# A change to a kernel

A Trainium2 kernel in raw Bass. Each change is traced through the code before it is run; then its result is given, and at the end why.

## The inputs

From the reference program:

~~~python
D_MODEL = 1024
BATCH = 1
SEQ = 512
DEPTH = 1
CHUNK = 64
PLE_DIM = 256
SG_BLOCK = 128
SG_GROUPS = 4
SG_WIDTH = 512
SG_GROUP_CH = SG_WIDTH // SG_GROUPS
SB_HEADS = 8
SB_HEAD_DIM = 64
SB_WIDTH = SB_HEADS * SB_HEAD_DIM
SB_QBLOCK = 128
IN_SIZES = (SG_WIDTH, SG_WIDTH, SB_WIDTH, SB_WIDTH, SB_WIDTH, D_MODEL, D_MODEL)
IN_PROJ_WIDTH = 2 * SG_WIDTH + 3 * SB_WIDTH + 2 * D_MODEL
IN_SPLITS = (SG_WIDTH, 2 * SG_WIDTH, 2 * SG_WIDTH + SB_WIDTH, 2 * SG_WIDTH + 2 * SB_WIDTH,
             2 * SG_WIDTH + 3 * SB_WIDTH, 2 * SG_WIDTH + 3 * SB_WIDTH + D_MODEL)
N_EXPERTS = 64
N_GROUPS = 8
TOPK_GROUPS = 4
TOP_K = 8
EXPERT_FF = 256
SHARED_FF = 256
ROUTED_SCALE = 2.5
MOE_BLOCK = 128
LN_EPS = 1e-5
DEEPNORM_ALPHA = (2.0 * DEPTH) ** 0.25
DEEPNORM_BETA = (8.0 * DEPTH) ** -0.25
kernel_name = "hybrid_sgmlp_stickbreak_moe_deepnorm"
_drawn_inputs = setup_inputs
def setup_inputs(seed: int = 0) -> dict:
    key = jax.random.key(seed)
    ks = jax.random.split(key, 26)
    L = DEPTH
    D = D_MODEL
    def nrm(k, shape, scale):
        return jax.random.normal(k, shape, jnp.float32) * scale
    return {
        "x": nrm(ks[0], (BATCH, SEQ, D), 1.0),
        "p": nrm(ks[1], (DEPTH, BATCH, SEQ, PLE_DIM), 1.0),
        "ln_in_g": 1.0 + nrm(ks[2], (D,), 0.02),
        "ln_in_b": nrm(ks[3], (D,), 0.02),
        "w_in": nrm(ks[4], (L, D, IN_PROJ_WIDTH), D ** -0.5),
        "sg_ln_g": 1.0 + nrm(ks[5], (L, SG_WIDTH), 0.02),
        "sg_ln_b": nrm(ks[6], (L, SG_WIDTH), 0.02),
        "sg_w_s": nrm(ks[7], (L, SG_GROUPS, SG_BLOCK, SG_BLOCK), SG_BLOCK ** -0.5),
        "sg_b_s": 1.0 + nrm(ks[8], (L, SG_GROUPS, SG_BLOCK), 0.1),
        "w_branch_a": nrm(ks[9], (L, SG_WIDTH, D), SG_WIDTH ** -0.5),
        "w_branch_b": nrm(ks[10], (L, SB_WIDTH, D), SB_WIDTH ** -0.5),
        "w_out": nrm(ks[11], (L, D, D), D ** -0.5 * DEEPNORM_BETA),
        "ln1_g": 1.0 + nrm(ks[12], (L, D), 0.02),
        "ln1_b": nrm(ks[13], (L, D), 0.02),
        "router_w": nrm(ks[14], (L, D, N_EXPERTS), D ** -0.5),
        "router_bias": nrm(ks[15], (L, N_EXPERTS), 0.01),
        "moe_w_gate": nrm(ks[16], (L, N_EXPERTS, D, EXPERT_FF), D ** -0.5),
        "moe_w_up": nrm(ks[17], (L, N_EXPERTS, D, EXPERT_FF), D ** -0.5),
        "moe_w_down": nrm(ks[18], (L, N_EXPERTS, EXPERT_FF, D), EXPERT_FF ** -0.5 * DEEPNORM_BETA),
        "sh_w_gate": nrm(ks[19], (L, D, SHARED_FF), D ** -0.5),
        "sh_w_up": nrm(ks[20], (L, D, SHARED_FF), D ** -0.5),
        "sh_w_down": nrm(ks[21], (L, SHARED_FF, D), SHARED_FF ** -0.5 * DEEPNORM_BETA),
        "ple_w_proj": nrm(ks[22], (L, PLE_DIM, D), PLE_DIM ** -0.5 * DEEPNORM_BETA),
        "ple_w_gate": nrm(ks[23], (L, D, D), D ** -0.5),
        "ln2_g": 1.0 + nrm(ks[24], (L, D), 0.02),
        "ln2_b": nrm(ks[25], (L, D), 0.02),
    }
def setup_inputs(seed=0):
    import zlib
    import numpy as np
    out = dict(_drawn_inputs(seed))
    spreads = {}
    factors = {'sg_ln_g': 3.49, 'sg_ln_b': 3.434, 'ln2_g': 2.854, 'ln2_b': 2.807}
    for name, (base, spread) in spreads.items():
        noise = np.random.default_rng([zlib.crc32(name.encode()), seed]).standard_normal(out[name].shape)
        drawn = base * np.exp(spread * noise) if base else spread * noise
        out[name] = __import__('jax').numpy.asarray(drawn.astype(out[name].dtype))
    for name, factor in factors.items():
        out[name] = (out[name] * factor).astype(out[name].dtype)
    return out
~~~

## The kernel

This version passes the check below. Parts that the changes do not touch are left out, as marked.

~~~python
from contextlib import ExitStack
import concourse.bass as bass
from concourse import mybir
P = 128
D = 1024
SEQ = 512
NT = SEQ // P
KD = D // P
SG = 512
SGG = 4
HEADS = 8
HD = 64
NE = 64
# ... lines 14 to 34 left out
class Memory:
    def __init__(self, nc, base, cap):
# ... lines 37 to 41 left out
        self.act_hi = at("act_hi", [P, KD, SEQ], F32R, 80)
        self.act_lo = at("act_lo", [P, KD, SEQ], F32R, 96)
# ... lines 44 to 54 left out
        self.ln_b = at("ln_b", [P, D], F32, 172)
# ... lines 56 to 65 left out
        self.ident = at("ident", [P, P], F32, 201)
# ... lines 67 to 74 left out
        self.rstd = at("rstd", [P, NT, 1], F32, 205.625)
        self.nmr = at("nmr", [P, NT, 1], F32, 205.75)
        self.eps = at("eps", [P, 1], F32, 206.125)
        self.peak = at("peak", [P, 1], F32, 205.875)
        self.peak_i = at("peak_i", [P, 1], I32, 206)
# ... lines 80 to 83 left out
        self.acc = at("acc_rows", [P, 2, D], F32, 144)
# ... lines 85 to 118 left out
        self.pT = at("pT", [P, 2, SEQ], F32, 116)
        self.p_w = at("p_w", [P, HC], F32, 120)
        self.gate_out = at("gate_out", [P, 2, 512], F32, 112)
        self.pp = at("pp", [P, NT, D], F32, 0)
        self.x_odd = [at(f"x_odd{i}", [P, 2, D], F32, kib) for i, kib in enumerate((144, 176))]
        self.ple_raw = [at(f"ple_raw{i}", [P, HC], F32, kib)[:] for i, kib in enumerate((128, 136, 184, 192))]
def make_constants(nc, m):
    with nc.semaphore("base_set") as base_set, nc.Block() as block:
        @block.gpsimd
        def _(pool):
# ... lines 129 to 153 left out
class NormSemaphores:
    def __init__(self, nc, ctx):
        def sem(name):
            return ctx.enter_context(nc.semaphore(f"norm_{name}"))
        self.rows_in = [sem(f"rows_in{t}") for t in range(NT)]
        self.affine_in, self.rows_out = sem("affine_in"), sem("rows_out")
        self.moments, self.rooted, self.stats_done = sem("moments"), sem("rooted"), sem("stats_done")
        self.scaled, self.gained, self.normed, self.turned = sem("scaled"), sem("gained"), sem("normed"), sem("turned")
        self.hi_done, self.lo_done, self.chain = sem("hi_done"), sem("lo_done"), sem("chain")
        self.norms = 0
        self.links = 0
class RowNorm:
    def __init__(self, nc, m, ps, s, banks=(0,)):
        self.nc, self.m, self.ps, self.s, self.banks = nc, m, ps, s, banks
        self.before = s.norms * NT
        self.affine_count = 32 * (s.norms + 1)
        s.norms += 1
    def load_affine(self, sp, gain, bias):
        sp.dma_start(self.m.ln_g[:], gain.partition_broadcast(P)).then_inc(self.s.affine_in, 16)
        sp.dma_start(self.m.ln_b[:], bias.partition_broadcast(P)).then_inc(self.s.affine_in, 16)
    def store(self, sp, t, rows):
        sp.wait_ge(self.s.normed, self.before + t + 1)
        sp.dma_start(rows[t * P:(t + 1) * P, :], self.m.x[:, t]).then_inc(self.s.rows_out, 16)
    def stored(self, sp):
        sp.wait_ge(self.s.rows_out, 16 * (self.before + NT))
# ... lines 179 to 182 left out
    def statistics(self, dve, t):
        nc, m = self.nc, self.m
        nc.vector.bn_stats(m.stats[:, t, 0], m.x[:, t, 0:512])
        self.chained(dve, nc.vector.bn_stats(m.stats[:, t, 1], m.x[:, t, 512:D]))
        nc.vector.bn_aggr(m.mv[:, t], m.stats[:, t]).then_inc(self.s.moments, 1)
    def deviate(self, act, t):
        act.wait_ge(self.s.moments, self.before + t + 1)
        deviation(self.nc, self.m, t).then_inc(self.s.rooted, 1)
    def finish(self, dve, t):
        dve.wait_ge(self.s.rooted, self.before + t + 1)
        scale_and_shift(self.nc, self.m, lambda ins: self.chained(dve, ins), t).then_inc(self.s.stats_done, 1)
    def centre(self, act, t):
        m = self.m
        act.wait_ge(self.s.stats_done, self.before + t + 1)
        self.nc.scalar.activation(m.x[:, t], m.x[:, t], ACT.Identity, bias=m.nmr[:, t],
                                  scale=m.rstd[:, t]).then_inc(self.s.scaled, 1)
    def gain(self, dve, t):
        m = self.m
        if t == 0:
# ... lines 202 to 213 stand in the diff
    def turn(self, pe, t):
        b = self.banks[t % len(self.banks)]
        pe.wait_ge(self.s.normed, self.before + t + 1)
        if t >= len(self.banks):
            pe.wait_ge(self.s.lo_done, self.before + t + 1 - len(self.banks))
        for k in range(KD):
            last = self.nc.tensor.transpose(self.ps[:, b + k // 4, (k % 4) * P:(k % 4 + 1) * P],
                                            self.m.x[:, t, k::KD], self.m.ident[:])
        last.then_inc(self.s.turned, 1)
    def high_part(self, act, t):
        act.wait_ge(self.s.turned, self.before + t + 1)
        self.nc.scalar.activation(self.m.act_hi[:, :, t * P:(t + 1) * P], self.view(t),
                                  ACT.Copy).then_inc(self.s.hi_done, 1)
    def low_part(self, dve, t):
        m = self.m
        dve.wait_ge(self.s.hi_done, self.before + t + 1)
        self.nc.vector.tensor_tensor(m.act_lo[:, :, t * P:(t + 1) * P], self.view(t),
                                     m.act_hi[:, :, t * P:(t + 1) * P].bitcast(F32),
                                     ALU.subtract).then_inc(self.s.lo_done, 1)
def input_norm_block(nc, m, ps, s, a, h0, ring):
    norm = RowNorm(nc, m, ps, s, banks=(0, 2))
    with nc.Block() as block:
        @block.sync
        def _(sp):
# ... lines 238 to 249 left out
        def _(dve):
# ... lines 251 to 260 left out
        def _(act):
            for t in range(NT + 1):
                if t < NT:
                    norm.deviate(act, t)
                    norm.centre(act, t)
                if t >= 1:
                    norm.high_part(act, t - 1)
                if t in (1, 2):
                    ring.split_hi(act, t - 1)
        @block.gpsimd
        def _(pool):
            for t in range(NT):
                norm.shift(pool, t)
                if t in (1, 2):
                    ring.split_lo(pool, t - 1, nc.gpsimd)
        @block.tensor
        def _(pe):
            for t in range(NT):
                norm.turn(pe, t)
# ... lines 280 to 297 left out
class WeightRing:
    def __init__(self, nc, m, ctx, tag, pieces, raw):
        self.nc, self.m, self.pieces, self.raw = nc, m, pieces, raw
        self.slots = len(raw)
        self.loaded = [ctx.enter_context(nc.semaphore(f"{tag}_loaded{i}")) for i in range(self.slots)]
        self.hi_split = ctx.enter_context(nc.semaphore(f"{tag}_hi_split"))
        self.lo_split = ctx.enter_context(nc.semaphore(f"{tag}_lo_split"))
        self.freed = {}
    def load(self, sp, i):
# ... lines 307 to 317 left out
    def split_hi(self, act, i):
        act.wait_ge(self.loaded[i % self.slots], self.loads_of(i))
        if i >= NSPLIT:
            act.wait_ge(*self.freed[i - NSPLIT])
        self.nc.scalar.activation(self.m.w_hi[:, i % NSPLIT], self.raw[i % self.slots],
                                  ACT.Copy).then_inc(self.hi_split, 1)
    def split_lo(self, eng, i, unit=None):
        eng.wait_ge(self.hi_split, i + 1)
        (unit or self.nc.vector).tensor_tensor(self.m.w_lo[:, i % NSPLIT], self.raw[i % self.slots],
                                     self.m.w_hi[:, i % NSPLIT].bitcast(F32),
                                     ALU.subtract).then_inc(self.lo_split, 1)
    def ready(self, pe, i):
        pe.wait_ge(self.lo_split, i + 1)
    def hi(self, i):
        return self.m.w_hi[:, i % NSPLIT].rearrange("p (k n) -> p k n", n=512)
    def lo(self, i):
        return self.m.w_lo[:, i % NSPLIT].rearrange("p (k n) -> p k n", n=512)
def product3(nc, out, x_hi, x_lo, w_hi, w_lo, first, last):
    nc.tensor.matmul(out, x_hi, w_hi, start=first, stop=False)
    nc.tensor.matmul(out, x_hi, w_lo, start=False, stop=False)
    return nc.tensor.matmul(out, x_lo, w_hi, start=False, stop=last)
def mix_block(nc, m, ps, a, ring):
    MAIN, SIDE, Z, TURN, YB = (0, 1), 2, (3, 4), (5, 6), 7
    NA = NT * HEADS
    with ExitStack() as ctx:
        def sem(name):
            return ctx.enter_context(nc.semaphore(f"mix_{name}"))
# ... lines 345 to 355 left out
        gate_sum, branch_sum, gate_ready, merged = sem("gate_sum"), sem("branch_sum"), sem("gate_ready"), sem("merged")
# ... lines 357 to 362 left out
        block = ctx.enter_context(nc.Block())
# ... lines 364 to 368 left out
        def _(sp):
# ... lines 370 to 377 left out
        def _(pe):
# ... lines 379 to 383 left out
            def rows_unit(u, c, t):
                unit_start(u)
                for half in range(2):
# ... lines 387 to 389 left out
                    for k in range(4):
                        kk = 4 * half + k
# ... lines 392 to 397 left out
            def features_unit(u, c, f):
                unit_start(u)
                for half in range(2):
# ... lines 401 to 403 left out
                    cols = slice(f * P, (f + 1) * P)
                    for k in range(4):
                        kk = 4 * half + k
# ... lines 407 to 442 left out
            def gate_part(g, part):
# ... lines 444 to 453 left out
                for k in (2 * (part % 2), 2 * (part % 2) + 1):
                    kk = 4 * (part // 2) + k
# ... lines 456 to 489 left out
            def turn(s):
# ... lines 491 to 525 left out
        def turned_view(bank):
            return ps[:, bank].rearrange("p (k n) -> p k n", n=P)
        @block.scalar
        def _(act):
# ... lines 530 to 589 left out
        def _(dve):
# ... lines 591 to 622 left out
            for t in range(NT):
                dve.wait_ge(gated, t + 1)
                for g in range(SGG):
                    cols = slice(g * P, (g + 1) * P)
# ... lines 627 to 646 left out
            def merge(g):
                j, t = divmod(g, NT)
                cols = slice((j % 2) * 512, (j % 2 + 1) * 512)
# ... lines 650 to 684 left out
def out_block(nc, m, ps, norm_semaphores, a, h0, h1, ring):
    MAIN, TURN = (4, 5), (0, 2)
    FIRST = DENSE_PIECES - 4
    with ExitStack() as ctx:
        def sem(name):
            return ctx.enter_context(nc.semaphore(f"out_{name}"))
        rows_in, turned, hi_done, lo_done = sem("rows_in"), sem("turned"), sem("hi_done"), sem("lo_done")
        summed, added = sem("summed"), sem("added")
        for half in range(2):
            ring.freed[FIRST + half], ring.freed[FIRST + 2 + half] = (summed, 2 * NT - 1), (summed, 2 * NT)
        norm = RowNorm(nc, m, ps, norm_semaphores, banks=(6,))
        block = ctx.enter_context(nc.Block())
        def turned_view(t):
            b = TURN[t % 2]
            return ps[:, b:b + 2].rearrange("p b (k n) -> p (b k) n", n=P)
        @block.sync
        def _(sp):
# ... lines 702 to 712 left out
        def _(pe):
            def turn(t):
                if t >= 2:
                    pe.wait_ge(lo_done, t - 1)
                for k in range(KD):
                    last = nc.tensor.transpose(ps[:, TURN[t % 2] + k // 4, (k % 4) * P:(k % 4 + 1) * P],
                                               m.merged[:, t, k::KD], m.ident[:])
                last.then_inc(turned, 1)
# ... lines 721 to 743 left out
        def _(act):
            def high_part(t):
                act.wait_ge(turned, t + 1)
                nc.scalar.activation(m.act_hi[:, :, t * P:(t + 1) * P], turned_view(t), ACT.Copy).then_inc(hi_done, 1)
# ... lines 748 to 763 left out
        def _(dve):
            def low_part(t):
                dve.wait_ge(hi_done, t + 1)
                nc.vector.tensor_tensor(m.act_lo[:, :, t * P:(t + 1) * P], turned_view(t),
                                        m.act_hi[:, :, t * P:(t + 1) * P].bitcast(F32),
                                        ALU.subtract).then_inc(lo_done, 1)
# ... lines 770 to 794 left out
        def _(pool):
            for t in range(NT):
                norm.shift(pool, t)
def routing_block(nc, m, ps, a, acc_dram, acc_odd_dram, ring):
    LOGIT, MAIN, TURN, SUM, POS, ALL = 0, (1, 2), 3, (4, 5), 6, 7
    with ExitStack() as ctx:
        def sem(name):
            return ctx.enter_context(nc.semaphore(f"route_{name}"))
# ... lines 803 to 807 left out
        turned, hT_ready, summed, acc_ready = sem("turned"), sem("hT_ready"), sem("summed"), sem("acc_ready")
        acc_out = [sem("acc_out0"), sem("acc_out1")]
        chain, index_base, zeros = sem("chain"), sem("index_base"), sem("zeros")
        block = ctx.enter_context(nc.Block())
        @block.sync
        def _(sp):
# ... lines 814 to 825 left out
        def _(pool):
# ... lines 827 to 834 left out
        def _(pe):
# ... lines 836 to 879 left out
        def _(act):
# ... lines 881 to 894 left out
        def _(dve):
# ... lines 896 to 950 left out
            for t in range(NT):
                dve.wait_ge(silu_out, t + 1)
                nc.vector.tensor_tensor(m.sh_h[:, t], m.sh_h[:, t], ps[:, MAIN[t % 2], FF:2 * FF],
                                        ALU.mult).then_inc(h_ready, 1)
            for t in range(NT):
                dve.wait_ge(summed, t + 1)
                if t >= 2:
                    dve.wait_ge(acc_out[t % 2], 48)
                nc.vector.scalar_tensor_tensor(out=m.acc[:, t % 2].rearrange("p (c n) -> p c n", n=512),
                                               in0=m.x[:, t].rearrange("p (c n) -> p c n", n=512), scalar=ALPHA,
                                               in1=ps[:, SUM[0]:SUM[1] + 1], op0=ALU.mult,
                                               op1=ALU.add).then_inc(acc_ready, 1)
# ... lines 963 to 966 left out
            chained(nc.vector.tensor_reduce(m.peak[:], ps[:, ALL, 0:NE], AX, ALU.max))
            nc.vector.tensor_copy(m.peak_i[:], m.peak[:])
class Expert:
    def __init__(self, r, quad, q):
        quad, q = quad + q // 4, q % 4
        self.r, self.quad, self.q = r, quad, q
        self.e = 4 * quad + q
        self.b = q % 2
        self.it = r * NE + self.e
        self.turn4 = r * (NE // 4) + quad + 1
# ... lines 977 to 983 stand in the diff
    ROUNDS = -(-SEQ // CAP)
    QUADS = NE // 4
    w_gate, w_up, w_down = a["moe_w_gate"][0], a["moe_w_up"][0], a["moe_w_down"][0]
    with ExitStack() as ctx:
        def sem(name):
            return ctx.enter_context(nc.semaphore(f"moe_{name}"))
        gu_in = [[sem(f"gu_in{b}{half}") for half in range(2)] for b in range(2)]
        dn_in = [sem(f"dn_in{b}") for b in range(2)]
        gu_hi, gu_lo, half_used = sem("gu_hi"), sem("gu_lo"), sem("half_used")
        dn_hi, dn_lo = sem("dn_hi"), sem("dn_lo")
        hot_ready, located, found, get_ready, put_ready = (sem("hot_ready"), sem("located"), sem("found"),
                                                           sem("get_ready"), sem("put_ready"))
        got = [sem(f"got{q}") for q in range(4)]
        put = [sem("put_even"), sem("put_odd")]
        x_turned, x_hi, x_lo = sem("x_turned"), sem("x_hi"), sem("x_lo")
# ... lines 999 to 1010 stand in the diff
                step(Expert(r, 0, q), q)
            with eng.Fori(1, QUADS - 2) as quad:
                for q in range(4):
                    step(Expert(r, quad, q))
            for quad in (QUADS - 2, QUADS - 1):
                for q in range(4):
                    step(Expert(r, quad, q), 4 * (quad - QUADS) + q)
        def x_banks():
            return ps[:, XT:XT + 2, 0:4 * CAP]
        @block.sync
        def _(sp):
            def load_gate_up(x):
                for half in range(2):
                    sp.wait_ge(gu_lo, 2 * x.it + half - 4 + 1 + 2 * LEAD)
# ... lines 1025 to 1029 left out
            def load_down(x):
                sp.wait_ge(dn_lo, x.it - 2 + 1 + LEAD)
                sp.dma_start(m.dn_raw[:, x.b:x.b + 1],
                             w_down[bass.ds(x.e, 1)].rearrange("o (p j) n -> p o (j n)", p=P)) \
                  .then_inc(dn_in[x.b], 16)
            def body(r):
                load_gate_up(Expert(r, 0, 0))
                load_gate_up(Expert(r, 0, 1))
                def step(x, at=0):
                    load_down(x)
# ... lines 1040 to 1048 stand in the diff
            pe.sem_inc(gu_sum, LEAD)
            pe.sem_inc(y_sum, LEAD)
            pe.sem_inc(x_turned, LEAD4)
            def locate(x):
                pe.wait_ge(hot_ready, x.it + 1)
                pe.wait_ge(found, x.it + LEAD)
                for t in range(NT):
                    last = nc.tensor.matmul(ps[0:CAP, TAGS, 0:6], m.onehot[:, x.b, t],
# ... lines 1057 to 1059 left out
            def turn_x(x):
                pe.wait_ge(got[x.q], 16 * x.turn4)
                pe.wait_ge(x_lo, x.it + LEAD)
# ... lines 1063 to 1066 left out
            def gate_up(x, half):
                pe.wait_ge(gu_lo, 2 * x.it + half + 1 + 2 * LEAD)
                if half == 0:
                    pe.wait_ge(x_lo, x.it + 1 + LEAD)
# ... lines 1071 to 1073 left out
                for k in range(4):
                    kk = 4 * half + k
                    cols = slice(kk * CAP, (kk + 1) * CAP)
# ... lines 1077 to 1087 left out
            def down(x):
# ... lines 1089 to 1091 left out
                for c in range(2):
                    for j in range(2):
                        rows, cols = slice(j * CAP, (j + 1) * CAP), slice(j * D + c * 512, j * D + (c + 1) * 512)
# ... lines 1095 to 1097 left out
            def body(r):
# ... lines 1099 to 1107 left out
                    gate_up(x, 1)
                    if at != -1:
                        turn_x(x.next(1))
                    if at != 0:
                        down(x.next(-1))
                all_experts(pe, r, step)
# ... lines 1114 to 1119 stand in the diff
                act.wait_ge(gu_in[x.b][half], 32 * x.turn2)
                act.wait_ge(gu_sum if half else half_used, x.it - 2 + 1 + LEAD)
                nc.scalar.activation(m.w_hi[:, 2 * x.b + half], m.gu_raw[:, 2 * x.b + half],
                                     ACT.Copy).then_inc(gu_hi, 1)
            def split_down(x):
                act.wait_ge(dn_in[x.b], 16 * x.turn2)
                act.wait_ge(y_sum, x.it - 2 + 1 + LEAD)
                nc.scalar.activation(m.dn_hi[:, x.b], m.dn_raw[:, x.b], ACT.Copy).then_inc(dn_hi, 1)
            def split_x(x):
                act.wait_ge(x_turned, x.it + 1 + LEAD4)
                nc.scalar.activation(m.xgT_hi[:, x.b].rearrange("p (c n) -> p c n", c=2), x_banks(),
                                     ACT.Copy).then_inc(x_hi, 1)
            def silu(x):
                act.wait_ge(gu_sum, x.it + 1 + LEAD)
                nc.scalar.activation(m.silu[0:CAP, x.b], ps[0:CAP, GU[x.b], 0:FF], ACT.Silu).then_inc(silu_out, 1)
            def split_hT(x):
                act.wait_ge(h_turned, x.it + 1)
                nc.scalar.activation(m.hT_hi[:, x.b], ps[:, HT, 0:2 * CAP], ACT.Copy).then_inc(hT_hi, 1)
            def scale_y(x):
                act.wait_ge(y_sum, x.it + 1 + LEAD)
                act.wait_ge(put[x.b], 16 * x.turn2)
                nc.scalar.activation(m.y[x.b][0:CAP].rearrange("p (c n) -> p c n", n=512), ps[0:CAP, Y:Y + 2],
                                     ACT.Copy,
                                     scale=m.found[0:CAP, bass.ds(x.e, 1), 1:2].rearrange("p o c -> p (o c)")) \
                  .then_inc(y_ready, 1)
            def body(r):
                split(Expert(r, 0, 0), 0)
                split(Expert(r, 0, 0), 1)
                split_x(Expert(r, 0, 0))
                def step(x, at=99):
                    if at != 0:
                        split_hT(x.next(-1))
                        split_down(x.next(-1))
# ... lines 1153 to 1170 stand in the diff
                dve.wait_ge(located, x.it - 1 + LEAD)
                nc.vector.tensor_tensor(m.onehot[:, x.b],
                                        m.slots[:, bass.ds(x.r * CAP, CAP)].unsqueeze(1).to_broadcast([P, NT, CAP]),
                                        m.slot_of[:, :, bass.ds(x.e, 1)].to_broadcast([P, NT, CAP]),
                                        ALU.is_equal).then_inc(hot_ready, 1)
            def find(x):
                dve.wait_ge(located, x.it + 1 + LEAD)
                nc.vector.tensor_reduce(m.found[0:CAP, bass.ds(x.e, 1), :].rearrange("p o c -> p (o c)"),
                                        ps[0:CAP, TAGS, 0:6].rearrange("p (c x) -> p c x", x=3),
                                        AX, ALU.add).then_inc(found, 1)
                dve.wait_ge(found, x.it + 1 + LEAD)
                dve.wait_ge(x_turned, x.it - 4 + 1 + LEAD4)
                nc.vector.tensor_scalar(m.get_idx[x.q][0:CAP],
                                        m.found[0:CAP, bass.ds(x.e, 1), 0:1].rearrange("p o c -> p (o c)"),
                                        FAR, None, ALU.add).then_inc(get_ready, 1)
            def put_list(x):
                dve.wait_ge(put[x.b], 16 * x.turn2)
                nc.vector.tensor_scalar(m.put_idx[x.b][0:CAP],
                                        m.found[0:CAP, bass.ds(x.e, 1), 0:1].rearrange("p o c -> p (o c)"),
                                        FAR, None, ALU.add).then_inc(put_ready, 1)
# ... lines 1191 to 1194 left out
            def split_down(x):
                dve.wait_ge(dn_hi, x.it + 1)
                nc.vector.tensor_tensor(m.dn_lo[:, x.b], m.dn_raw[:, x.b], m.dn_hi[:, x.b].bitcast(F32),
                                        ALU.subtract).then_inc(dn_lo, 1)
# ... lines 1199 to 1203 left out
            def times_up(x):
                dve.wait_ge(silu_out, x.it + 1)
                nc.vector.tensor_tensor(m.h[0:CAP, x.b], m.silu[0:CAP, x.b], ps[0:CAP, GU[x.b], FF:2 * FF],
                                        ALU.mult).then_inc(h_ready, 1)
            def split_hT(x):
                dve.wait_ge(hT_hi, x.it + 1)
                nc.vector.tensor_tensor(m.hT_lo[:, x.b], ps[:, HT, 0:2 * CAP], m.hT_hi[:, x.b].bitcast(F32),
                                        ALU.subtract).then_inc(hT_lo, 1)
            def body(r):
# ... lines 1213 to 1216 left out
                split(Expert(r, 0, 0), 0)
                split(Expert(r, 0, 0), 1)
                split_x(Expert(r, 0, 0))
                def step(x, at=99):
                    if at != 0:
                        split_hT(x.next(-1))
                        split_down(x.next(-1))
                    if at != -1:
                        split(x.next(1), 0)
                    if not -4 <= at <= -1:
# ... lines 1227 to 1232 stand in the diff
                    put_list(x)
# ... lines 1234 to 1242 stand in the diff
            dve.sem_inc(gu_lo, 2 * LEAD)
            dve.sem_inc(dn_lo, LEAD)
# ... lines 1245 to 1251 stand in the diff
            for b in range(2):
                nc.gpsimd.dma_start(m.y[b][0:1], h1[b:b + 1]).then_inc(put[b], 16)
            for q in range(4):
                nc.gpsimd.memset(m.xg[q][:], 0.0).then_inc(cleared, 1)
            def gather(x):
                pool.wait_ge(get_ready, x.it + 1)
                pool.wait_ge(x_turned, x.it - 4 + 1 + LEAD4)
                pool.sem_inc(passed, 1)
                pool.wait_ge(cleared, 4)
                nc.gpsimd.indirect_dma_start(out=m.xg[x.q][0:CAP], out_offset=None, in_=h1,
                                             in_offset=bass.IndirectOffsetOnAxis(ap=m.get_idx[x.q][0:CAP], axis=0),
                                             bounds_check=last_token, oob_is_err=False).then_inc(got[x.q], 16)
            def scatter(x):
                pool.wait_ge(y_ready, x.it + 1 + LEAD)
                pool.wait_ge(put_ready, x.it + 1)
                pool.wait_ge(put[x.b], 16 * x.turn2)
                pool.sem_inc(passed, 1)
                pool.wait_ge(cleared, 4)
                nc.gpsimd.indirect_dma_start(out=(acc_dram, acc_odd_dram)[x.b],
                                             out_offset=bass.IndirectOffsetOnAxis(ap=m.put_idx[x.b][0:CAP], axis=0),
                                             in_=m.y[x.b][0:CAP], in_offset=None, bounds_check=last_token,
                                             oob_is_err=False, compute_op=ALU.add).then_inc(put[x.b], 16)
            def body(r):
                for q in range(4):
                    gather(Expert(r, 0, q))
                def step(x, at=99):
                    if not -4 <= at <= -1:
                        gather(x.next(4))
                    if at != 0:
                        scatter(x.next(-1))
                all_experts(pool, r, step)
                scatter(Expert(r, QUADS - 1, 3))
# ... lines 1284 to 1437 stand in the diff
    acc_dram = nc.dram_tensor("residual_rows", [SEQ, D], F32, kind="Internal").ap()
    acc_odd_dram = nc.dram_tensor("odd_rows", [SEQ, D], F32, kind="Internal").ap()
    m = Memory(nc, (nc.sbuf_base + 31) // 32 * 32, CAP)
    with ExitStack() as ctx:
# ... lines 1442 to 1455 stand in the diff
def kernel(**inputs):
    import numpy as _np
    import concourse.bacc as _bacc
    from concourse import mybir as _mybir
    from concourse.bass_utils import run_bass_kernel_spmd as _run
# ... lines 1461 to 1470 left out
~~~

## The check

Each version is built for the chip and then run in the instruction-level simulator with its race detector on. The run must end, and the outputs must be finite and agree with the reference within bounds. A version can fail by a data race, a semaphore race, a deadlock, NaN or inf, wrong values, a read of memory that it has not written, or a refusal by the build. The simulator fills memory that was never written with NaN and refuses most reads of bytes that still belong to an earlier tile. The race detector takes semaphore waits and drains, with what follows from them, as order. Queue order serves between TensorE's matmuls and transposes, except in the row-tile case below; on another engine it does not order a compute instruction's write after an earlier compute instruction's read, whatever the distance. It also counts as data races, when nothing orders them, two engines on one PSUM bank and 32-partition quadrant, reads included; two matmuls from different row tiles of one tiling mode into one bank and quadrant; and two Pool instructions in which different Q7 cores both read or both write the same 16 partitions, the cores being counted from each operand's start partition. A wait on an engine's compute instruction covers its earlier compute instructions. Most reads of SBUF or PSUM bytes last written under another tensor's name are refused, padding included.

## Change 1, to the kernel above

~~~diff
--- before.py
+++ after.py
@@ -202,12 +202,12 @@
             dve.wait_ge(self.s.affine_in, self.affine_count)
         dve.wait_ge(self.s.scaled, self.before + t + 1)
         self.nc.vector.tensor_tensor(m.x[:, t], m.x[:, t], m.ln_g[:], ALU.mult).then_inc(self.s.gained, 1)
-    def shift(self, pool, t):
+    def shift(self, eng, t, unit=None):
         m = self.m
         if t == 0:
-            pool.wait_ge(self.s.affine_in, self.affine_count)
-        pool.wait_ge(self.s.gained, self.before + t + 1)
-        self.nc.gpsimd.tensor_tensor(m.x[:, t], m.x[:, t], m.ln_b[:], ALU.add).then_inc(self.s.normed, 1)
+            eng.wait_ge(self.s.affine_in, self.affine_count)
+        eng.wait_ge(self.s.gained, self.before + t + 1)
+        (unit or self.nc.gpsimd).tensor_tensor(m.x[:, t], m.x[:, t], m.ln_b[:], ALU.add).then_inc(self.s.normed, 1)
     def view(self, t):
         b = self.banks[t % len(self.banks)]
         return self.ps[:, b:b + 2].rearrange("p b (k n) -> p (b k) n", n=P)
@@ -977,7 +977,7 @@
         self.turn2 = r * (NE // 2) + 2 * quad + q // 2 + 1
     def next(self, n):
         return Expert(self.r, self.quad, self.q + n)
-def experts_block(nc, m, ps, a, h1, acc_dram, acc_odd_dram, CAP, loads):
+def experts_block(nc, m, ps, a, h1, acc_dram, acc_odd_dram, CAP, embedding):
     GU, HT, XT, Y, TAGS = (0, 1), 2, 3, 5, 7
     LEAD = 2
     LEAD4 = 4
@@ -999,12 +999,14 @@
         gu_sum, silu_out, h_ready = sem("gu_sum"), sem("silu_out"), sem("h_ready")
         h_turned, hT_hi, hT_lo, y_sum, y_ready = (sem("h_turned"), sem("hT_hi"), sem("hT_lo"), sem("y_sum"),
                                                   sem("y_ready"))
-        cleared, passed, splits_over = sem("cleared"), sem("passed"), sem("splits_over")
+        cleared, passed = sem("cleared"), sem("passed")
         block = ctx.enter_context(nc.Block())
+        peak = [None]
+        embedding.begin()
         def rounds(eng, body):
-            peak = eng.value_load(m.peak_i[0:1, 0:1], min_val=0, max_val=SEQ)
+            peak[0] = eng.value_load(m.peak_i[0:1, 0:1], min_val=0, max_val=SEQ)
             with eng.Fori(0, ROUNDS) as r:
-                with eng.If(peak > r * CAP):
+                with eng.If(peak[0] > r * CAP):
                     body(r)
         def all_experts(eng, r, step):
             for q in range(4):
@@ -1040,9 +1042,11 @@
                     if at not in (-1, -2):
                         load_gate_up(x.next(2))
                 all_experts(sp, r, step)
+                with sp.If(peak[0] <= (r + 1) * CAP):
+                    sp.wait_ge(gu_lo, 2 * ((r + 1) * NE) + 2 * LEAD)
+                    embedding.load_early(sp)
             rounds(sp, body)
-            sp.wait_ge(splits_over, 1)
-            loads.start(sp)
+            embedding.sync(sp)
         @block.tensor
         def _(pe):
             pe.sem_inc(half_used, LEAD)
@@ -1114,6 +1118,7 @@
                 turn_h(Expert(r, QUADS - 1, 3))
                 down(Expert(r, QUADS - 1, 3))
             rounds(pe, body)
+            embedding.tensor(pe)
         @block.scalar
         def _(act):
             def split(x, half):
@@ -1153,18 +1158,19 @@
                     if at != -1:
                         split(x.next(1), 0)
                         split(x.next(1), 1)
+                    else:
+                        split_down(x)
                     silu(x)
                     if at != -1:
                         split_x(x.next(1))
                     if at != 0:
                         scale_y(x.next(-1))
                 all_experts(act, r, step)
-                last = Expert(r, QUADS - 1, 3)
-                split_hT(last)
-                split_down(last)
-                scale_y(last)
+                split_hT(Expert(r, QUADS - 1, 3))
+                scale_y(Expert(r, QUADS - 1, 3))
             act.sem_inc(y_ready, LEAD)
             rounds(act, body)
+            embedding.scalar(act)
         @block.vector
         def _(dve):
             def one_hot(x):
@@ -1227,6 +1233,8 @@
                         find(x.next(4))
                     if at != -1:
                         split(x.next(1), 1)
+                    else:
+                        split_down(x)
                     times_up(x)
                     if at != -1:
                         split_x(x.next(1))
@@ -1234,9 +1242,7 @@
                     if not -5 <= at <= -1:
                         one_hot(x.next(5))
                 all_experts(dve, r, step)
-                last = Expert(r, QUADS - 1, 3)
-                split_hT(last)
-                split_down(last)
+                split_hT(Expert(r, QUADS - 1, 3))
             dve.sem_inc(found, LEAD)
             dve.sem_inc(x_lo, LEAD)
             dve.sem_inc(h_ready, LEAD)
@@ -1245,7 +1251,7 @@
             dve.sem_inc(hT_lo, LEAD)
             dve.sem_inc(located, LEAD)
             rounds(dve, body)
-            nc.vector.memset(m.rstd[:], 0.0).then_inc(splits_over, 1)
+            embedding.vector(dve)
         @block.gpsimd
         def _(pool):
             last_token = pool.to_reg(SEQ - 1)
@@ -1284,154 +1290,167 @@
                 for b in range(2):
                     pool.wait_ge(put[b], 16 * ((r + 1) * (NE // 2) + 1))
             rounds(pool, body)
-class EmbeddingLoads:
-    def __init__(self, nc, m, ctx, a):
-        self.m, self.a = m, a
+            embedding.gpsimd(pool)
+class Embedding:
+    MAIN, TURN, PT = (0, 1), (3, 5), (2, 7)
+    def __init__(self, nc, m, ps, ctx, norm_semaphores, a, acc_dram, acc_odd_dram, out):
+        def sem(name):
+            return ctx.enter_context(nc.semaphore(f"ple_{name}"))
+        self.nc, self.m, self.ps, self.a, self.norm_semaphores = nc, m, ps, a, norm_semaphores
+        self.acc, self.out = (acc_dram, acc_odd_dram), out
         w = a["ple_w_gate"][0].rearrange("(p k) n -> p k n", p=P)
         self.ring = WeightRing(nc, m, ctx, "ple", [w[:, 4 * half:4 * half + 4, c * 512:(c + 1) * 512]
                                                    for c in range(2) for half in range(2)], m.ple_raw)
-        self.p_in, self.pw_in = (ctx.enter_context(nc.semaphore(f"ple_{n}")) for n in ("p_in", "pw_in"))
-    def start(self, sp):
+        self.p_in, self.pw_in, self.scattered = sem("p_in"), sem("pw_in"), sem("scattered")
+        self.rows_in = [sem(f"rows_in{t}") for t in range(NT)]
+        self.p_turned, self.pT_ready, self.p_sum, self.p_out = sem("p_turned"), sem("pT_ready"), sem("p_sum"), sem("p_out")
+        self.row_sum, self.turned, self.hi_done, self.lo_done = (sem("row_sum"), sem("turned"), sem("hi_done"),
+                                                                 sem("lo_done"))
+        self.summed, self.gate_ready, self.gate_used, self.added = (sem("summed"), sem("gate_ready"),
+                                                                    sem("gate_used"), sem("added"))
+    def begin(self):
+        self.norm = RowNorm(self.nc, self.m, self.ps, self.norm_semaphores)
+    def turned_view(self, t):
+        b = self.TURN[t % 2]
+        return self.ps[:, b:b + 2].rearrange("p b (k n) -> p (b k) n", n=P)
+    def load_early(self, sp):
         m, a = self.m, self.a
         sp.dma_start(m.p[:], a["p"][0, 0].rearrange("(t p) d -> p t d", p=P)).then_inc(self.p_in, 16)
         sp.dma_start(m.p_w[:], a["ple_w_proj"][0].rearrange("(p j) n -> p (j n)", p=P)).then_inc(self.pw_in, 16)
-        for i in range(4):
-            self.ring.load(sp, i)
-def embedding_block(nc, m, ps, norm_semaphores, a, loads, acc_dram, acc_odd_dram, out):
-    MAIN, TURN, PT = (4, 5), (0, 2), 6
-    ring = loads.ring
-    with ExitStack() as ctx:
-        def sem(name):
-            return ctx.enter_context(nc.semaphore(f"ple_{name}"))
-        rows_in = [sem(f"rows_in{t}") for t in range(NT)]
-        p_turned, pT_ready, p_sum, p_out = sem("p_turned"), sem("pT_ready"), sem("p_sum"), sem("p_out")
-        row_sum, turned, hi_done, lo_done = sem("row_sum"), sem("turned"), sem("hi_done"), sem("lo_done")
-        summed, gate_ready, gate_used, added = sem("summed"), sem("gate_ready"), sem("gate_used"), sem("added")
-        norm = RowNorm(nc, m, ps, norm_semaphores)
-        block = ctx.enter_context(nc.Block())
-        def turned_view(t):
-            b = TURN[t % 2]
-            return ps[:, b:b + 2].rearrange("p b (k n) -> p (b k) n", n=P)
-        @block.sync
-        def _(sp):
-            for t in range(NT):
-                sp.dma_start(m.x[:, t], acc_dram[t * P:(t + 1) * P, :]).then_inc(rows_in[t], 16)
-                sp.dma_start(m.x_odd[t // 2][:, t % 2], acc_odd_dram[t * P:(t + 1) * P, :]).then_inc(rows_in[t], 16)
-            norm.load_affine(sp, a["ln2_g"][0], a["ln2_b"][0])
-            for t in range(NT):
-                norm.store(sp, t, out)
-            norm.stored(sp)
-        @block.gpsimd
-        def _(pool):
-            for t in range(NT):
-                pool.wait_ge(rows_in[t], 32)
-                nc.gpsimd.tensor_tensor(m.x[:, t], m.x[:, t], m.x_odd[t // 2][:, t % 2], ALU.add).then_inc(row_sum, 1)
-            for t in range(NT):
-                norm.shift(pool, t)
-        @block.tensor
-        def _(pe):
-            def turn(t):
-                pe.wait_ge(row_sum, t + 1)
-                if t >= 2:
-                    pe.wait_ge(lo_done, t - 1)
-                for k in range(KD):
-                    last = nc.tensor.transpose(ps[:, TURN[t % 2] + k // 4, (k % 4) * P:(k % 4 + 1) * P],
-                                               m.x[:, t, k::KD], m.ident[:])
-                last.then_inc(turned, 1)
-            pe.wait_ge(loads.p_in, 16)
-            for t in range(NT):
-                if t >= 2:
-                    pe.wait_ge(pT_ready, t - 1)
-                for j in range(2):
-                    last = nc.tensor.transpose(ps[:, PT + t % 2, j * P:(j + 1) * P], m.p[:, t, j::2], m.ident[:])
-                last.then_inc(p_turned, 1)
-            pe.wait_ge(loads.pw_in, 16)
-            for u in range(2 * NT):
-                t, c = divmod(u, 2)
-                if c == 0:
-                    pe.wait_ge(pT_ready, t + 1)
+        self.ring.load(sp, 0)
+        self.ring.load(sp, 1)
+    def sync(self, sp):
+        m = self.m
+        sp.wait_ge(self.scattered, 1)
+        for t in range(NT):
+            sp.dma_start(m.x[:, t], self.acc[0][t * P:(t + 1) * P, :]).then_inc(self.rows_in[t], 16)
+            sp.dma_start(m.x_odd[t // 2][:, t % 2], self.acc[1][t * P:(t + 1) * P, :]).then_inc(self.rows_in[t], 16)
+            if t < 2:
+                self.ring.load(sp, t + 2)
+        self.norm.load_affine(sp, self.a["ln2_g"][0], self.a["ln2_b"][0])
+        for t in range(NT):
+            self.norm.store(sp, t, self.out)
+        self.norm.stored(sp)
+    def gpsimd(self, pool):
+        nc, m = self.nc, self.m
+        pool.sem_inc(self.scattered, 1)
+        for t in range(NT):
+            pool.wait_ge(self.rows_in[t], 32)
+            nc.gpsimd.tensor_tensor(m.x[:, t], m.x[:, t], m.x_odd[t // 2][:, t % 2], ALU.add).then_inc(self.row_sum, 1)
+        for t in range(NT - 1):
+            self.norm.shift(pool, t)
+    def tensor(self, pe):
+        nc, m, ps, ring, MAIN = self.nc, self.m, self.ps, self.ring, self.MAIN
+        def turn(t):
+            pe.wait_ge(self.row_sum, t + 1)
+            if t >= 2:
+                pe.wait_ge(self.lo_done, t - 1)
+            b = self.TURN[t % 2]
+            for k in range(KD):
+                last = nc.tensor.transpose(ps[:, b + k // 4, (k % 4) * P:(k % 4 + 1) * P], m.x[:, t, k::KD], m.ident[:])
+            last.then_inc(self.turned, 1)
+        pe.wait_ge(self.p_in, 16)
+        for t in range(NT):
+            if t >= 2:
+                pe.wait_ge(self.pT_ready, t - 1)
+            for j in range(2):
+                last = nc.tensor.transpose(ps[:, self.PT[t % 2], j * P:(j + 1) * P], m.p[:, t, j::2], m.ident[:])
+            last.then_inc(self.p_turned, 1)
+        pe.wait_ge(self.pw_in, 16)
+        for u in range(2 * NT):
+            t, c = divmod(u, 2)
+            if c == 0:
+                pe.wait_ge(self.pT_ready, t + 1)
+            if u >= 2:
+                pe.wait_ge(self.p_out, u - 1)
+            for j in range(2):
+                last = nc.tensor.matmul(ps[:, MAIN[c]], m.pT[:, j, t * P:(t + 1) * P],
+                                        m.p_w[:, j * D + c * 512:j * D + (c + 1) * 512],
+                                        start=(j == 0), stop=(j == 1))
+            last.then_inc(self.p_sum, 1)
+        turn(0)
+        turn(1)
+        for u in range(2 * NT):
+            t, c = divmod(u, 2)
+            if u < 2:
+                pe.wait_ge(self.p_out, 2 * NT - 1 + u)
+            else:
+                pe.wait_ge(self.gate_ready, u - 1)
+            if c == 0:
+                pe.wait_ge(self.lo_done, t + 1)
+            for kk in range(KD):
+                i = 2 * c + kk // 4
+                if t == 0 and kk % 4 == 0:
+                    ring.ready(pe, i)
+                last = product3(nc, ps[:, MAIN[c]], m.act_hi[:, kk, t * P:(t + 1) * P],
+                                m.act_lo[:, kk, t * P:(t + 1) * P], ring.hi(i)[:, kk % 4],
+                                ring.lo(i)[:, kk % 4], kk == 0, kk == KD - 1)
+            last.then_inc(self.summed, 1)
+            if c == 1 and t + 2 < NT:
+                turn(t + 2)
+    def scalar(self, act):
+        nc, m, ps, ring = self.nc, self.m, self.ps, self.ring
+        def high_part(t):
+            act.wait_ge(self.turned, t + 1)
+            nc.scalar.activation(m.act_hi[:, :, t * P:(t + 1) * P], self.turned_view(t),
+                                 ACT.Copy).then_inc(self.hi_done, 1)
+        for t in range(NT):
+            act.wait_ge(self.p_turned, t + 1)
+            nc.scalar.activation(m.pT[:, :, t * P:(t + 1) * P],
+                                 ps[:, self.PT[t % 2], 0:2 * P].rearrange("p (j n) -> p j n", n=P),
+                                 ACT.Copy).then_inc(self.pT_ready, 1)
+        ring.split_hi(act, 0)
+        ring.split_hi(act, 1)
+        high_part(0)
+        ring.split_hi(act, 2)
+        high_part(1)
+        ring.split_hi(act, 3)
+        for t in range(NT):
+            for u in (2 * t, 2 * t + 1):
+                act.wait_ge(self.summed, u + 1)
                 if u >= 2:
-                    pe.wait_ge(p_out, u - 1)
-                for j in range(2):
-                    last = nc.tensor.matmul(ps[:, MAIN[u % 2]], m.pT[:, j, t * P:(t + 1) * P],
-                                            m.p_w[:, j * D + c * 512:j * D + (c + 1) * 512],
-                                            start=(j == 0), stop=(j == 1))
-                last.then_inc(p_sum, 1)
-            turn(0)
-            turn(1)
-            for u in range(2 * NT):
-                t, c = divmod(u, 2)
-                if u < 2:
-                    pe.wait_ge(p_out, 2 * NT - 1 + u)
-                else:
-                    pe.wait_ge(gate_ready, u - 1)
-                if c == 0:
-                    pe.wait_ge(lo_done, t + 1)
-                for kk in range(KD):
-                    i = 2 * c + kk // 4
-                    if t == 0 and kk % 4 == 0:
-                        ring.ready(pe, i)
-                    last = product3(nc, ps[:, MAIN[u % 2]], m.act_hi[:, kk, t * P:(t + 1) * P],
-                                    m.act_lo[:, kk, t * P:(t + 1) * P], ring.hi(i)[:, kk % 4],
-                                    ring.lo(i)[:, kk % 4], kk == 0, kk == KD - 1)
-                last.then_inc(summed, 1)
-                if c == 1 and t + 2 < NT:
-                    turn(t + 2)
-        @block.scalar
-        def _(act):
-            def high_part(t):
-                act.wait_ge(turned, t + 1)
-                nc.scalar.activation(m.act_hi[:, :, t * P:(t + 1) * P], turned_view(t), ACT.Copy).then_inc(hi_done, 1)
-            for t in range(NT):
-                act.wait_ge(p_turned, t + 1)
-                nc.scalar.activation(m.pT[:, :, t * P:(t + 1) * P],
-                                     ps[:, PT + t % 2, 0:2 * P].rearrange("p (j n) -> p j n", n=P),
-                                     ACT.Copy).then_inc(pT_ready, 1)
-            for i in range(4):
-                ring.split_hi(act, i)
-            high_part(0)
-            high_part(1)
-            for t in range(NT):
-                for u in (2 * t, 2 * t + 1):
-                    act.wait_ge(summed, u + 1)
-                    if u >= 2:
-                        act.wait_ge(added, u - 1)
-                    nc.scalar.activation(m.gate_out[:, u % 2], ps[:, MAIN[u % 2]],
-                                         ACT.Sigmoid).then_inc(gate_ready, 1)
-                if t + 2 < NT:
-                    high_part(t + 2)
-                norm.deviate(act, t)
-                norm.centre(act, t)
-        @block.vector
-        def _(dve):
-            def low_part(t):
-                dve.wait_ge(hi_done, t + 1)
-                nc.vector.tensor_tensor(m.act_lo[:, :, t * P:(t + 1) * P], turned_view(t),
-                                        m.act_hi[:, :, t * P:(t + 1) * P].bitcast(F32),
-                                        ALU.subtract).then_inc(lo_done, 1)
-            for t in range(NT):
-                for c in range(2):
-                    dve.wait_ge(p_sum, 2 * t + c + 1)
-                    nc.vector.tensor_copy(m.pp[:, t, c * 512:(c + 1) * 512], ps[:, MAIN[c]]).then_inc(p_out, 1)
-                ring.split_lo(dve, t)
-            low_part(0)
-            low_part(1)
-            for t in range(NT):
-                for c in range(2):
-                    u = 2 * t + c
-                    cols = slice(c * 512, (c + 1) * 512)
-                    dve.wait_ge(gate_ready, u + 1)
-                    nc.vector.tensor_tensor(m.gate_out[:, c], m.gate_out[:, c], m.pp[:, t, cols],
-                                            ALU.mult).then_inc(gate_used, 1)
-                    dve.wait_ge(gate_used, u + 1)
-                    nc.vector.tensor_tensor(m.x[:, t, cols], m.x[:, t, cols], m.gate_out[:, c],
-                                            ALU.add).then_inc(added, 1)
-                dve.wait_ge(added, 2 * t + 2)
-                norm.statistics(dve, t)
-                if t + 2 < NT:
-                    low_part(t + 2)
-                norm.finish(dve, t)
-                norm.gain(dve, t)
+                    act.wait_ge(self.added, u - 1)
+                nc.scalar.activation(m.gate_out[:, u % 2], ps[:, self.MAIN[u % 2]],
+                                     ACT.Sigmoid).then_inc(self.gate_ready, 1)
+            if t + 2 < NT:
+                high_part(t + 2)
+            self.norm.deviate(act, t)
+            self.norm.centre(act, t)
+    def vector(self, dve):
+        nc, m, ps, ring = self.nc, self.m, self.ps, self.ring
+        def low_part(t):
+            dve.wait_ge(self.hi_done, t + 1)
+            nc.vector.tensor_tensor(m.act_lo[:, :, t * P:(t + 1) * P], self.turned_view(t),
+                                    m.act_hi[:, :, t * P:(t + 1) * P].bitcast(F32),
+                                    ALU.subtract).then_inc(self.lo_done, 1)
+        for t in range(NT):
+            for c in range(2):
+                dve.wait_ge(self.p_sum, 2 * t + c + 1)
+                nc.vector.tensor_copy(m.pp[:, t, c * 512:(c + 1) * 512], ps[:, self.MAIN[c]]).then_inc(self.p_out, 1)
+            if t % 2:
+                ring.split_lo(dve, t // 2)
+        low_part(0)
+        ring.split_lo(dve, 2)
+        low_part(1)
+        ring.split_lo(dve, 3)
+        for t in range(NT):
+            for c in range(2):
+                u = 2 * t + c
+                cols = slice(c * 512, (c + 1) * 512)
+                dve.wait_ge(self.gate_ready, u + 1)
+                nc.vector.tensor_tensor(m.gate_out[:, c], m.gate_out[:, c], m.pp[:, t, cols],
+                                        ALU.mult).then_inc(self.gate_used, 1)
+                dve.wait_ge(self.gate_used, u + 1)
+                nc.vector.tensor_tensor(m.x[:, t, cols], m.x[:, t, cols], m.gate_out[:, c],
+                                        ALU.add).then_inc(self.added, 1)
+            dve.wait_ge(self.added, 2 * t + 2)
+            self.norm.statistics(dve, t)
+            if t + 2 < NT:
+                low_part(t + 2)
+            self.norm.finish(dve, t)
+            self.norm.gain(dve, t)
+        dve.wait_ge(self.norm_semaphores.normed, self.norm.before + NT - 1)
+        self.norm.shift(dve, NT - 1, nc.vector)
 def encoder_block(nc, a, out, CAP=SLOTS):
     h0 = nc.dram_tensor("h0_rows", [SEQ, D], F32, kind="Internal").ap()
     h1 = nc.dram_tensor("h1_rows", [SEQ, D], F32, kind="Internal").ap()
@@ -1442,14 +1461,13 @@
         ps = ctx.enter_context(nc.psum_tensor("ps", [P, 8, 512], F32))
         norm = NormSemaphores(nc, ctx)
         ring = WeightRing(nc, m, ctx, "dense", dense_pieces(a), [m.raw[:, i] for i in range(NRAW)])
-        loads = EmbeddingLoads(nc, m, ctx, a)
+        embedding = Embedding(nc, m, ps, ctx, norm, a, acc_dram, acc_odd_dram, out[0])
         make_constants(nc, m)
         input_norm_block(nc, m, ps, norm, a, h0, ring)
         mix_block(nc, m, ps, a, ring)
         out_block(nc, m, ps, norm, a, h0, h1, ring)
         routing_block(nc, m, ps, a, acc_dram, acc_odd_dram, ring)
-        experts_block(nc, m, ps, a, h1, acc_dram, acc_odd_dram, CAP, loads)
-        embedding_block(nc, m, ps, norm, a, loads, acc_dram, acc_odd_dram, out[0])
+        experts_block(nc, m, ps, a, h1, acc_dram, acc_odd_dram, CAP, embedding)
 _INS = ["x", "p", "ln_in_g", "ln_in_b", "w_in", "sg_ln_g", "sg_ln_b", "sg_w_s", "sg_b_s", "w_branch_a", "w_branch_b",
         "w_out", "ln1_g", "ln1_b", "router_w", "router_bias", "moe_w_gate", "moe_w_up", "moe_w_down", "sh_w_gate",
         "sh_w_up", "sh_w_down", "ple_w_proj", "ple_w_gate", "ln2_g", "ln2_b"]
~~~

### Trace

1. Hunks in order.
 - `shift` takes an engine and an optional `unit`; it touches `m.x`, `ln_b`, `gained`, `normed`.
 - `experts_block` takes `embedding`; `splits_over` goes; `peak` becomes a list; `embedding.begin()` builds the norm.
 - Sync: at the end of a round, an `If` waits on `gu_lo` and calls `load_early`; `embedding.sync` follows the rounds.
 - Scalar and Vector: `split_down` of the last expert moves into its step; the `rstd` memset goes.
 - All five engines run the embedding after their rounds, in the same block. Banks become MAIN 0,1; TURN 3 and 5; PT 2 and 7.
 - The last shift runs on Vector. Row loads now wait for `scattered`.
 - `encoder_block` builds `Embedding` and drops the separate block, so its barrier goes too.

2. `load_early` must run exactly once. A round runs if `peak[0] > r * CAP`; the load runs if also `peak[0] <= (r + 1) * CAP`. Only the last active round meets both; at peak 512 that is r = ROUNDS-1, since ROUNDS*CAP >= 512. Each engine's `rounds` sets `peak[0]` before tracing its own body, so Sync compares its own value. Tokens choose experts, so peak is above 0.

3. The count in `sp.wait_ge(gu_lo, 2 * ((r + 1) * NE) + 2 * LEAD)`: Vector starts `gu_lo` at 4 and adds two per expert. At r=0 the wait is 132 = 4+128, all gate/up splits. At r=1 it is 260. The early targets are `p_w` (120 to 128 KiB) and `ple_raw` 0 and 1 (128 to 144). `p` and `gu_raw` have their addresses in left-out lines. The old code began these loads after the last Vector split, also with scatters in flight; the new wait drops only the down splits. `ple_raw` 2 and 3 (184 to 200) are held back until after `scattered`, which fits a division between gate/up and down raw weights.

4. Can the moved `split_down(63)` deadlock? On Scalar it waits `dn_in[1]` and `y_sum >= 63-2+1+2`, the sum of expert 61. Tensor runs `down(61)` in step 62, fed by Scalar's and Vector's step 62 splits of 61, both before step 63 on their queues. Sync's `load_down(63)` needs `dn_lo` of 61. Vector's `split_down(63)` waits `dn_hi >= 64`, then overwrites `dn_lo[:,1]`; Scalar's `y_sum` wait already covers `down(61)`'s read. Expert 62 uses slot 0. The counts stay in expert order, and no cycle forms.

5. Do embedding writes hit expert data without the barrier? Tensor's first transposes come after all its expert matmuls. The Trainium skill says matmuls start and complete in program order, so `p_turned` covers them. Scalar waits `p_turned` up to 4 before `ring.split_hi(act, 0)` overwrites `w_hi[:,0]`; Tensor's reads of that slot are finished. Vector's `split_lo` waits `hi_split`, which carries the same order. `pT` at 116 is written after `p_turned`, which follows `p_in` and the `gu_lo` wait.

6. `pp` occupies 0 to 16 KiB and is written after `p_sum`, while the last scatter may still run. Any matmul operand there is covered by `p_sum`. Only the scatter source `m.y` or its index list would be exposed, and their addresses are left out. No printed line puts either in 0 to 16 KiB.

7. PSUM against the last expert. Bank 2 (HT): Tensor's `down(63)` consumes `hT_hi/hT_lo`, whose splits read that bank; its own wait is in left-out lines. Bank 7 (TAGS): `find` precedes `get_ready`, the gather and `turn_x`'s `got` wait. Banks 0 and 1 were read by silu and `times_up` before `h_ready`; that wait in `turn_h` is not printed. Banks 3,4 are released by `gate_up`'s `x_lo` wait. Banks 5,6 hold Y, read by `scale_y(63)` with no later Tensor wait in the expert code. That is the sharp case: `turn(1)` writes 5,6. It first waits `row_sum >= 2`, which follows `rows_in`, then `scattered`, then both `put` waits, then `y_ready` of 63. This closes it.

8. Row loads and accumulated DRAM: Pool's body waits both `put` semaphores at `16 * ((r + 1) * (NE // 2) + 1)`, then `pool.sem_inc(self.scattered, 1)`. A sequencer increment is safe here because it follows DMA completion waits. Sync waits 1, then reads both DRAM tensors and loads `x_odd`, `ple_raw` 2,3 and the affine rows. The chain covers all expert users.

9. Embedding progress. Tensor p units: u=2 waits `p_out >= 1`, u=7 waits 6. Vector pauses at t=1 for `hi_split >= 1` and at t=3 for 2; Scalar reaches both after four pT copies, without Vector. Then Scalar: `high_part(0)`, split 2, `high_part(1)`, split 3. Tensor issues `turn(0)` and `turn(1)` before any gate unit, so both parts proceed. Unit 0 needs `p_out` 7, `lo_done` 1, `lo_split` 1 and 2; unit 1 needs `lo_split` 3 and 4, arriving after `low_part(1)`. A middle unit, u=4 (t=2), needs `gate_ready` 3 and `lo_done` 3; `turn(2)` went after u=1 and `low_part(2)` after statistics 0. Unit 7 needs `gate_ready` 6. The banks are disjoint: 0,1 against 3 to 6, with 2 and 7 only for p.

10. The shared `normed`: two earlier norms give `before = 8`, because `begin()` is called after the out block. Pool raises it to 11 for t=0..2. Vector waits `normed >= 11`, then its shift waits `gained >= 12` and makes 12. The wait prevents Vector's increment from standing in for a Pool row. Vector waited for the affine rows in `gain(0)`. Both inputs are 128-partition SBUF tensors, legal on Vector. Store t=3 waits 12.

11. Removed pieces: the `rstd` memset was only a signal; `scale_and_shift` precedes `centre`'s read, with `stats_done` between. Live semaphores grow by about 25, short of the 256 on the core, of which some are reserved.

12. No fault follows from printed lines. The riskiest new access is `turn(1)` into Y's banks, closed by `pe.wait_ge(self.row_sum, t + 1)`. The residual risk is unseen placement of `m.y` against `pp`, which would be a data race. The forecast is a pass.

Verdict before the run: it passes the check (chance of passing: 78 in 100).

### Result

The version passed the check.

## Why change 1 passed

A near version failed with a semaphore race:

~~~text
SemaphoreRace: DVE (I-7116) increments semaphore 111:norm_normed from 11 to 12 and is not ordered after SP (I-4027)'s wait for it >= 9, which can be met by Pool (I-7505) (incremented it to 9) and also by this update: on hardware the wait may pass after either.
~~~

From that version to this one:

~~~diff
--- before.py
+++ after.py
@@ -1043,6 +1043,6 @@
                         load_gate_up(x.next(2))
                 all_experts(sp, r, step)
-                sp.wait_ge(gu_lo, 2 * ((r + 1) * NE) + 2 * LEAD)
                 with sp.If(peak[0] <= (r + 1) * CAP):
+                    sp.wait_ge(gu_lo, 2 * ((r + 1) * NE) + 2 * LEAD)
                     embedding.load_early(sp)
             rounds(sp, body)
@@ -1450,4 +1450,5 @@
             self.norm.finish(dve, t)
             self.norm.gain(dve, t)
+        dve.wait_ge(self.norm_semaphores.normed, self.norm.before + NT - 1)
         self.norm.shift(dve, NT - 1, nc.vector)
 def encoder_block(nc, a, out, CAP=SLOTS):
~~~

The easiest break was `normed`. Before the change Pool made all four increments per norm; now Pool shifts rows 0 to 2 and Vector shifts row 3, so two engines count on one semaphore. Two earlier norms make `before` 8, so `store` for row 0 waits for 9, and Vector's increment belongs at 12.

The near version lacks `dve.wait_ge(self.norm_semaphores.normed, self.norm.before + NT - 1)`. Its message says exactly this: Vector's increment from 11 to 12 is not ordered after SP's wait for `>= 9`, which Pool's increment or Vector's could meet. `shift` on Vector waited only for `gained`, which Vector itself raises, so Pool could still be working on row 0. A store of row 0 could then read unshifted data; that outcome was not run.

With the line, Vector waits for 11. That value needs all three Pool increments, so Vector's own cannot be the one that meets an earlier wait, and row 3's increment is always the twelfth. The rule, for a `>=` wait and increments of 1 as here, is that an increment which a wait did not count must be ordered after that wait or after the increments that the wait counted; here it is the second. The other differing hunk only moves the `gu_lo` wait inside the `If`, and the message does not touch it.

On a chip. No chip run of this version is shown, and a pass in the simulator leaves that open.

The trace in hindsight. The forecast was right. Step 10 decided it: the count of 8, then 11, then 12, and the stated purpose of the Vector wait, match the near version's message. Step 12 instead ranked `turn(1)` as the riskiest access.

Step 9 is false in "unit 1 needs `lo_split` 3 and 4, arriving after `low_part(1)`": `ring.split_lo(dve, 2)` stands before `low_part(1)`, so 3 precedes it and 4 follows. Step 11 is false in "grow by about 25": 25 is the class's total; 17 are new to that scope. Step 3 is false in "the new wait drops only the down splits": the old wait came after all of Vector's rounds, so the new one also drops Vector's last `times_up`, `split_x`, `put_list` and `split_hT` calls, which follow the last gate/up split on its queue.

Steps 3, 6 and 7 rested on left-out addresses and waits; the pass settles them for the simulator only.

To carry over. When part of a loop's counted work moves to a second engine that increments the same semaphore, check that each increment of the new engine is ordered after every earlier wait that did not count it, or after the increments which that wait counted, as here by a wait for the other engine's last count, so that it cannot satisfy an earlier wait.
